# A change to a kernel

A Trainium2 kernel in raw Bass. Each change is traced through the code before it is run; then its result is given, and at the end why.

## The inputs

From the reference program:

~~~python
D_MODEL = 1024
BATCH = 1
SEQ = 512
DEPTH = 1
DEC_BATCH = 1
DEC_SEQ = 1024
PAST_LEN = 128
GRID_W = 64
N_Q_HEADS = 8
N_KV_HEADS = 2
GQA_GROUP = N_Q_HEADS // N_KV_HEADS
HEAD_DIM = 64
ATTN_WIDTH = N_Q_HEADS * HEAD_DIM
KV_WIDTH = N_KV_HEADS * HEAD_DIM
ROPE_THETA = 10000.0
Q_BLOCK = 128
M_HEADS = 4
M_HEAD_DIM = 128
M_WIDTH = M_HEADS * M_HEAD_DIM
M_CHUNK = 64
N_GATE_PRE = 4 * M_HEADS
D_FF = 2816
CONV_W = 3
EPS = 1e-6
IN_SIZES = (ATTN_WIDTH, KV_WIDTH, KV_WIDTH,
            M_WIDTH, M_WIDTH, M_WIDTH, M_WIDTH,
            N_GATE_PRE,
            D_MODEL, D_MODEL)
D_IN = ATTN_WIDTH + 2 * KV_WIDTH + 4 * M_WIDTH + N_GATE_PRE + 2 * D_MODEL
kernel_name = "hybrid_axial_gqa_mlstm_convffn_encoder"
_drawn_inputs = setup_inputs
def setup_inputs(seed: int = 0) -> dict:
    key = jax.random.key(seed)
    ks = jax.random.split(key, 24)
    f32 = jnp.float32
    def w(k, shape, fan_in):
        return jax.random.normal(k, shape, f32) * (fan_in ** -0.5)
    def gain(k, shape):
        return 1.0 + 0.05 * jax.random.normal(k, shape, f32)
    kb = jax.random.split(ks[17], 4)
    fbias = jnp.linspace(3.0, 6.0, M_HEADS, dtype=f32)
    b_if = jnp.concatenate([
        0.1 * jax.random.normal(kb[0], (M_HEADS,), f32),
        fbias + 0.1 * jax.random.normal(kb[1], (M_HEADS,), f32),
        0.1 * jax.random.normal(kb[2], (M_HEADS,), f32),
        fbias + 0.1 * jax.random.normal(kb[3], (M_HEADS,), f32)])
    b_if = jnp.tile(b_if[None], (DEPTH, 1))
    return {
        "x_prompt": jax.random.normal(ks[0], (BATCH, SEQ, D_MODEL), f32),
        "x_sample": jax.random.normal(ks[1], (DEC_BATCH, DEC_SEQ, D_MODEL), f32),
        "norm_mix_pre": gain(ks[2], (DEPTH, D_MODEL)),
        "w_in": w(ks[3], (DEPTH, D_MODEL, D_IN), D_MODEL),
        "b_if": b_if,
        "q_norm": gain(ks[4], (DEPTH, HEAD_DIM)),
        "k_norm": gain(ks[5], (DEPTH, HEAD_DIM)),
        "mlstm_norm": gain(ks[6], (DEPTH, M_WIDTH)),
        "w_attn_o": w(ks[7], (DEPTH, ATTN_WIDTH, D_MODEL), ATTN_WIDTH),
        "w_mlstm_o": w(ks[8], (DEPTH, M_WIDTH, D_MODEL), M_WIDTH),
        "w_out": w(ks[9], (DEPTH, D_MODEL, D_MODEL), D_MODEL),
        "norm_mix_post": gain(ks[10], (DEPTH, D_MODEL)),
        "norm_ffn_pre": gain(ks[11], (DEPTH, D_MODEL)),
        "w_up": w(ks[12], (DEPTH, D_MODEL, 2 * D_FF), D_MODEL),
        "conv_w": w(ks[13], (DEPTH, CONV_W, D_FF), CONV_W),
        "conv_b": 0.01 * jax.random.normal(ks[14], (DEPTH, D_FF), f32),
        "w_down": w(ks[15], (DEPTH, D_FF, D_MODEL), D_FF),
        "norm_ffn_post": gain(ks[16], (DEPTH, D_MODEL)),
    }
def setup_inputs(seed=0):
    import zlib
    import numpy as np
    out = dict(_drawn_inputs(seed))
    spreads = {}
    factors = {'q_norm': 8.0, 'k_norm': 8.0, 'conv_b': 8.0, 'mlstm_norm': 2.683}
    for name, (base, spread) in spreads.items():
        noise = np.random.default_rng([zlib.crc32(name.encode()), seed]).standard_normal(out[name].shape)
        drawn = base * np.exp(spread * noise) if base else spread * noise
        out[name] = __import__('jax').numpy.asarray(drawn.astype(out[name].dtype))
    for name, factor in factors.items():
        out[name] = (out[name] * factor).astype(out[name].dtype)
    return out
~~~

## The kernel

This version passes the check below. Parts that the changes do not touch are left out, as marked.

~~~python
from contextlib import ExitStack
import concourse.bass as bass
from concourse import mybir
F32 = mybir.dt.float32
F32R = mybir.dt.float32r
ACT = mybir.ActivationFunctionType
ALU = mybir.AluOpType
AX_X = mybir.AxisListType.X
P = 128
D = 1024
KD = D // P
SEG_TILES = (4, 8)
NT = sum(SEG_TILES)
TOK = NT * P
CH = 512
NCH = TOK // CH
GRID_W = 64
HEAD = 64
NQ, NKV = 8, 2
# ... lines 20 to 22 left out
MH, MD = 4, 128
# ... lines 24 to 35 left out
SEG_OF_CHUNK = [(0, 4), (4, 12), (4, 12)]
# ... lines 37 to 43 left out
def norm_and_qkv(nc, k):
    with ExitStack() as ctx:
        def sb(name, shape, dt=F32):
            return ctx.enter_context(nc.sbuf_tensor(name, shape, dt))
        used = []
        def sem(name):
            used.append(ctx.enter_context(nc.semaphore(name)))
            return used[-1]
# ... lines 52 to 98 left out
        tile_of_qk = [x.rearrange("(a p) t -> p a t", p=P) for x in (k.qk_hi, k.qk_lo)]
        def cols(t):
            return slice(t * P, (t + 1) * P)
# ... lines 102 to 241 left out
        def _(dve):
# ... lines 243 to 259 left out
            def qk_norm(t):
                b = t % 2
                dve.wait_ge(qk_squared, t + 1)
                dve.tensor_reduce(qstat[:, 0, :], qk_sq[:, :, :], AX_X, ALU.add).then_inc(qk_summed, 1)
# ... lines 264 to 341 left out
        def _(pe):
            def turn_x(t):
# ... lines 344 to 346 left out
                for kt in range(KD):
                    last = pe.transpose(pT[:, kt, :], xs[:, t % 2, kt * P:(kt + 1) * P], k.ident[:, :])
# ... lines 349 to 365 left out
            def turn_qk(t):
# ... lines 367 to 371 left out
                for a in range(QK // P):
                    pe.transpose(pR[:, a, :], qk_r[:, 2 * a:2 * a + 2, :].rearrange("p h d -> p (h d)"),
                                 k.ident[:, :])
                pe.transpose(pR[:, QK // P, :], g_pad[:, t % 2, :], k.ident[:, :]).then_inc(qk_turned, 1)
# ... lines 376 to 394 left out
class Projection:
    RAW, OUT, SLOTS, PASS = 2, 4, 10, 16
    def __init__(self, nc, ctx, k):
        def sb(name, shape, dt=F32):
            return ctx.enter_context(nc.sbuf_tensor(name, shape, dt))
        def sem(name):
            return ctx.enter_context(nc.semaphore(name))
# ... lines 402 to 412 left out
    def ends(self, start, units):
        out, done = [], start
        for n in units:
            out.append(list(range(done // KD, (done + n) // KD)))
# ... lines 417 to 464 left out
    def low(self, dve, g):
        if g >= self.groups:
            return
        dve.wait_ge(self.hi_done, g + 1)
        dve.tensor_tensor(self.w_lo[:, g % 2], self.raw[:, g % 2], self.w_hi[:, g % 2].bitcast(F32),
                          ALU.subtract).then_inc(self.split, 1)
    def keep(self, act, g):
        act.wait_ge(self.product, g + 1)
        if g >= self.OUT:
            act.wait_ge(self.z_out[g % self.OUT], 16 * (g // self.OUT))
        act.activation(self.z_st[:, g % self.OUT, :], self.pZ[:, g % 2, :], ACT.Copy).then_inc(self.kept, 1)
    def unit(self, pe, x):
        g, kt = divmod(x, KD)
        cc, i = divmod(g, self.PASS)
        b, j = g % 2, KD * cc + kt
        s = j % self.slots
        if kt == 0:
            pe.wait_ge(self.split, g + 1)
            if g >= 2:
                pe.wait_ge(self.kept, g - 1)
        if i == 0 and j >= self.KEPT:
            pe.wait_ge(self.h_in[s], 32 * (j // self.slots + (0 if s < self.KEPT else 1)))
        done = mm3(pe, self.pZ[:, b, :], self.w_hi[:, b, kt, :], self.w_lo[:, b, kt, :],
                   self.h_hi[:, s, :], self.h_lo[:, s, :], kt == 0, kt == KD - 1)
        if kt == KD - 1:
            done.then_inc(self.product, 1)
        elif i == self.PASS - 1:
            done.then_inc(self.h_free, 1)
    def run(self, pe, n):
        for x in range(self.begun, self.begun + n):
            self.unit(pe, x)
        self.begun += n
def attention(nc, k):
    with ExitStack() as ctx:
        def sb(name, shape, dt=F32):
            return ctx.enter_context(nc.sbuf_tensor(name, shape, dt))
        used = []
        def sem(name):
            used.append(ctx.enter_context(nc.semaphore(name)))
            return used[-1]
        H2 = HEAD
        fill = k.fill
        fill.pZ = ctx.enter_context(nc.psum_tensor("pZ_a", [P, 2, CH], F32))
        UNITS = [(g, c, NQ // NKV * g + j) for g in range(NKV) for c in range(NCH) for j in range(NQ // NKV)]
        KT = [SEG_OF_CHUNK[c][1] - SEG_OF_CHUNK[c][0] for _, c, _ in UNITS]
        STEPS = [(u, s) for u in range(len(UNITS)) for s in range(KT[u] // 2)]
        NU, NS = len(UNITS), len(STEPS)
        FIRST = [STEPS.index((u, 0)) for u in range(NU)] + [NS]
# ... lines 513 to 524 stand in the diff
        q_st, q_m = sb("q_stack", [P, 3, CH], F32R), sb("q_max", [P, 3, CH], F32R)
        k_st, k_m = sb("k_stack", [P, TOK], F32R), sb("k_low", [P, TOK], F32R)
        v_both = sb("v_both", [P, NT, 2 * H2], F32R)
        ones = sb("att_ones", [P, 2], F32R)
        probs = sb("probs", [P, 2, 2 * CH])
        p_hi, p_lo = sb("p_hi", [P, 3, 2 * CH], F32R), sb("p_lo", [P, 3, 2 * CH], F32R)
# ... lines 531 to 537 stand in the diff
        gi, gf, t0, t1 = (sb(f"gate_{n}", [R, TOK]) for n in ("gi", "gf", "t0", "t1"))
        g_ones = sb("gate_ones", [P, 2 * CH])
        wide_ones = g_ones[:, 0:4 * P].rearrange("p (q t) -> p q t", t=P)
        pS = ctx.enter_context(nc.psum_tensor("pS", [P, 2, CH], F32))
# ... lines 542 to 548 stand in the diff
        m_turned, m_kept = sem("m_turned"), sem("m_kept")
        scored, exped, hi_done, lo_done = sem("scored"), sem("exped"), sem("p_hi_done"), sem("p_lo_done")
        added_up, weighed = sem("p_added"), sem("weighed")
        folded, fold_hi, fold_split = sem("p_folded"), sem("fold_hi"), sem("fold_split")
        summed, inverted, widened = sem("p_summed"), sem("inverted"), sem("r_widened")
        r_turned, normed = sem("r_turned"), sem("o_normed")
        halved, o_added, a_out = sem("o_halved"), sem("o_added"), [sem(f"a_out{b}") for b in range(2)]
        g_act, g_dve, g_turned, g_cols, scans_out = (sem("gate_act"), sem("gate_dve"), sem("gate_turned"),
                                                     sem("gate_cols"), sem("gate_out"))
        block = ctx.enter_context(nc.Block())
        def keys(u, step):
            first = SEG_OF_CHUNK[UNITS[u][1]][0] + 2 * step
            return first, first + 1
        def slots():
            return range(-LEAD, NS)
        def ending(i):
            return [u for u in range(NU) if FIRST[u + 1] == i + 1]
        def starting(i):
            return [u for u in range(NU) if FIRST[u] == i]
        def ended_before(i):
            return ENDS[i + LEAD - 1] if i > -LEAD else []
        def pieces_until(i):
            return sum(len(x) for x in PIECES[:i + LEAD])
# ... lines 572 to 578 stand in the diff
        def piece_bank(at):
            return M_AT["piece", at] % 2
        def wait_bank(pe, m):
            if m >= 2:
                kind, n = M_ORDER[m - 2]
                pe.wait_ge(m_kept if kind == "turn" else reduced, n + 1)
        SCANS_FROM = 10
        halves = ((0, 0, 8), (1, 8, NT))
        gate_banks = ((pS[:, 0, :], pS[:, 1, :]), (pM[:, 0, :], pM[:, 1, :]))
        @block.sync
        def _(sp):
            def load_q(u):
                g, c, h = UNITS[u]
                b = u % 3
                if u >= 3:
                    sp.wait_ge(scored, 2 * FIRST[u - 2])
                cols = slice(c * CH, (c + 1) * CH)
                for dst, src in ((q_st[0:H2, b, :], k.qk_hi), (q_st[H2:P, b, :], k.qk_lo), (q_m[0:H2, b, :], k.qk_hi)):
                    sp.dma_start(dst.bitcast(F32), src[h * H2:(h + 1) * H2, cols]).then_inc(q_in[b], 16)
            def load_k(g, s):
                cols = slice(0, CH) if s == 0 else slice(CH, TOK)
                rows = slice((NQ + g) * H2, (NQ + g + 1) * H2)
                for dst, src in ((k_st[0:H2, cols], k.qk_hi), (k_st[H2:P, cols], k.qk_hi), (k_m[0:H2, cols], k.qk_lo)):
                    sp.dma_start(dst.bitcast(F32), src[rows, cols]).then_inc(kv_in[s], 16)
            def load_v(g, s):
                t = slice(0, SEG_TILES[0]) if s == 0 else slice(SEG_TILES[0], NT)
                for half, src in ((0, k.v_hi), (1, k.v_lo)):
                    sp.dma_start(v_both[:, t, half * H2:(half + 1) * H2].bitcast(F32),
                                 src.rearrange("(t p) d -> p t d", p=P)[:, t, g * H2:(g + 1) * H2]).then_inc(v_in[s], 16)
            def store_a(u):
# ... lines 609 to 621 stand in the diff
                sp.dma_start(dst[32 * q:32 * q + MH, :],
# ... lines 623 to 628 stand in the diff
                if i == seg1:
                    sp.wait_ge(scored, 2 * seg1)
                    load_k(1, 0)
                    sp.wait_ge(weighed, seg1)
                    load_v(1, 0)
                if i == half_way - 1:
                    sp.wait_ge(scored, 2 * half_way)
                    load_k(1, 1)
                if i == half_way:
                    sp.wait_ge(weighed, half_way)
                    load_v(1, 1)
                for u in ending(i - 3):
                    store_a(u)
                for g in ended_before(i):
                    fill.load_w(sp, g + 4)
                    fill.store(sp, g)
                fill.load_ready(sp, START + sum(DUE[:i + LEAD]))
                if i == SCANS_FROM + 2 * 12:
                    sp.wait_ge(g_dve, 11)
                    for d in range(2):
                        sp.dma_start(k.negA[d * MH:(d + 1) * MH, :], gf[32 * d:32 * d + MH, :]).then_inc(scans_out, 16)
            for g in ended_before(NS):
                fill.load_w(sp, g + 4)
                fill.store(sp, g)
            fill.load_ready(sp, START + sum(DUE))
            store_a(NU - 1)
            for g in ENDS[-1]:
                fill.load_w(sp, g + 4)
                fill.store(sp, g)
            fill.wait_stores(sp, fill.groups // 2)
            for b in range(2):
                sp.wait_ge(a_out[b], 16 * (NU // 2))
            sp.wait_ge(scans_out, 32)
        @block.gpsimd
        def _(pool):
            pool.memset(k_m[H2:H2 + 1, :].bitcast(F32), -1.0).then_inc(fixed, 1)
            pool.wait_ge(fixed, 1)
            pool.memset(ones[:, :].bitcast(F32), 1.0).then_inc(fixed, 1)
            pool.wait_ge(fixed, 2)
            for i, (u, s) in enumerate(STEPS):
                pool.wait_ge(exped, 2 * (i + 1))
                if s == 0:
                    if u >= 2:
                        pool.wait_ge(folded, u - 1)
                    pool.tensor_copy(acc[:, u % 2, :], probs[:, i % 2, :]).then_inc(added_up, 1)
                else:
                    pool.wait_ge(added_up, i)
                    pool.tensor_tensor(acc[:, u % 2, :], acc[:, u % 2, :], probs[:, i % 2, :], ALU.add).then_inc(added_up, 1)
        @block.scalar
        def _(act):
# ... lines 679 to 690 left out
            def keep_top(u):
                act.wait_ge(m_turned, u + 1)
                act.wait_ge(q_in[u % 3], 48 * (u // 3 + 1))
                act.activation(q_m[H2:H2 + 1, u % 3, :], pM[H2:H2 + 1, turn_bank(u), :], ACT.Copy).then_inc(m_kept, 1)
            def halve(u):
                act.wait_ge(weighed, FIRST[u + 1])
                if u:
                    act.wait_ge(o_added, u)
                act.activation(o_half[:, :], pO[H2:P, :], ACT.Copy).then_inc(halved, 1)
            def gate_parts(n):
                if n == 0:
                    act.wait_ge(bias_in, 64)
                    act.activation(gi[:, :], k.gates[0:R, :], ACT.Identity, bias=bias_i[:, 0:1]).then_inc(g_act, 1)
                elif n == 1:
                    act.activation(gf[:, :], k.gates[R:2 * R, :], ACT.Identity, bias=bias_f[:, 0:1]).then_inc(g_act, 1)
                elif n == 2:
                    act.wait_ge(g_act, 2)
                    act.activation(t0[:, :], gf[:, :], ACT.Abs).then_inc(g_act, 1)
                elif n == 3:
                    act.wait_ge(g_act, 3)
                    act.activation(t1[:, :], t0[:, :], ACT.Exp, scale=-1.0).then_inc(g_act, 1)
                elif n == 4:
                    act.wait_ge(g_act, 4)
                    act.activation(t0[:, :], t1[:, :], ACT.Ln, bias=k.one[0:R, 0:1]).then_inc(g_act, 1)
            for i in slots():
                if i + 1 >= 0 and i + 1 < NS:
                    exp(i + 1)
                if i + 1 >= 0 and i + 1 < NS:
                    keep_hi(i + 1)
                for u in starting(i + 3):
                    keep_top(u)
                for g in ended_before(i):
                    fill.keep(act, g)
                    fill.high(act, g + 2)
                for u in ending(i):
                    halve(u)
                gate_parts(i - 4)
            for g in (*ended_before(NS), *ENDS[-1]):
                fill.keep(act, g)
                fill.high(act, g + 2)
            act.wait_ge(g_turned, 2)
            for bank, n0, n1 in halves:
                for d in range(2):
                    act.activation(k.floor[:, d, n0:n1, :],
                                   gate_banks[1][bank][:, 0:(n1 - n0) * R].rearrange("p (t r) -> p t r", r=R)[:, :, 32 * d:32 * d + MH],
                                   ACT.Exp).then_inc(g_act, 1)
            act.wait_ge(g_act, 9)
        @block.vector
        def _(dve):
# ... lines 740 to 761 stand in the diff
                                  ALU.subtract).then_inc(lo_done, 1)
            def fold(u):
                dve.wait_ge(added_up, FIRST[u + 1])
                dve.tensor_tensor(s_f[:, :], acc[:, u % 2, 0:CH], acc[:, u % 2, CH:2 * CH], ALU.add).then_inc(folded, 1)
                dve.wait_ge(folded, u + 1)
                if u:
                    dve.wait_ge(summed, u)
                dve.tensor_copy(s_hi[:, :], s_f[:, :]).then_inc(fold_hi, 1)
                dve.wait_ge(fold_hi, u + 1)
                dve.tensor_tensor(s_lo[:, :], s_f[:, :], s_hi[:, :].bitcast(F32), ALU.subtract).then_inc(fold_split, 1)
            def add_halves(u):
                dve.wait_ge(halved, u + 1)
                if u >= 2:
                    dve.wait_ge(normed, u - 1)
                dve.tensor_tensor(o_sum[:, u % 2, :], pO[0:H2, :], o_half[:, :], ALU.add).then_inc(o_added, 1)
            def invert(u):
                dve.wait_ge(summed, u + 1)
                dve.reciprocal(rinv[:, :], pD[:, 0:8].rearrange("p (q e) -> p q e", e=2)[:, :, 0]).then_inc(inverted, 1)
                dve.wait_ge(inverted, u + 1)
                if u:
                    dve.wait_ge(r_turned, u)
                dve.tensor_tensor(rwide[:, :, :], wide_ones, rinv[:, :].unsqueeze(2).to_broadcast([P, 4, P]),
                                  ALU.mult).then_inc(widened, 1)
            def normalise(u):
                dve.wait_ge(r_turned, u + 1)
                dve.wait_ge(o_added, u + 1)
                if u >= 2:
                    dve.wait_ge(a_out[u % 2], 16 * (u // 2))
                dve.tensor_tensor(o_out[:, u % 2, :], o_sum[:, u % 2, :], pD[0:H2, :], ALU.mult).then_inc(normed, 1)
            def scan(out_t, data1, op1, n):
                s0, s1 = ((0, SEG_TILES[0] * P), (SEG_TILES[0] * P, TOK))[n // 2]
                if n % 2 == 0:
                    dve.tensor_tensor_scan(out_t[0:32, s0:s1], g_ones[0:32, 0:s1 - s0], data1[0:32, s0:s1], 0.0,
                                           ALU.mult, op1).then_inc(g_dve, 1)
                else:
                    rev = slice(s1 - 1, s0 - 1 if s0 else None, -1)
                    dve.tensor_tensor_scan(out_t[32:64, rev], g_ones[32:64, 0:s1 - s0], data1[32:64, rev], 0.0,
                                           ALU.mult, op1).then_inc(g_dve, 1)
            def gate_scans(n):
                if n == 0:
                    dve.wait_ge(g_act, 5)
                    dve.scalar_tensor_tensor(out=gf[:, :], in0=gf[:, :], scalar=0.0, in1=t0[:, :],
                                             op0=ALU.min, op1=ALU.subtract).then_inc(g_dve, 1)
                elif n < 5:
                    dve.wait_ge(g_dve, 1)
                    scan(t1, gf, ALU.add, n - 1)
                elif n == 5:
                    dve.wait_ge(g_dve, 5)
                    dve.tensor_tensor(gi[:, :], gi[:, :], t1[:, :], ALU.subtract).then_inc(g_dve, 1)
                elif n < 10:
                    dve.wait_ge(g_dve, 6)
                    scan(t0, gi, ALU.max, n - 6)
                elif n == 10:
                    dve.wait_ge(g_dve, 10)
                    dve.tensor_scalar(gf[:, :], t0[:, :], -1.0, None, ALU.mult).then_inc(g_dve, 1)
                elif n == 11:
                    dve.wait_ge(g_dve, 11)
                    dve.tensor_tensor(t0[:, :], gf[:, :], t1[:, :], ALU.subtract).then_inc(g_dve, 1)
            for dst in (bias_i, bias_f):
                dve.memset(dst[:, :], 0.0).then_inc(bias_zero, 1)
            dve.memset(tops[:, :, :], 0.0).then_inc(fixed_v, 1)
            dve.memset(g_ones[:, :], 1.0).then_inc(fixed_v, 1)
            dve.wait_ge(fixed_v, 2)
            for i in slots():
                if i + 1 >= 0 and i + 1 < NS:
                    keep_lo(i + 1)
                for u in ending(i - 2):
                    invert(u)
                for u in ending(i - 3):
                    normalise(u)
                for u in ending(i):
                    fold(u)
                for g in ended_before(i):
                    fill.low(dve, g + 2)
                for u, p in PIECES[i + LEAD]:
                    reduce(u, p)
                for u in starting(i + 4):
                    top(u)
                for u in ending(i):
                    add_halves(u)
                if i >= SCANS_FROM and (i - SCANS_FROM) % 2 == 0:
                    gate_scans((i - SCANS_FROM) // 2)
            for g in ended_before(NS):
                fill.low(dve, g + 2)
            invert(NU - 1)
            normalise(NU - 1)
            for g in ENDS[-1]:
                fill.low(dve, g + 2)
            dve.wait_ge(g_turned, 1)
            for bank, n0, n1 in halves:
                for d in range(2):
                    last = dve.tensor_copy(k.a_col[:, d, n0:n1, :],
                                           gate_banks[0][bank][:, 0:(n1 - n0) * R].rearrange("p (t r) -> p t r", r=R)[:, :, 32 * d:32 * d + MH])
            last.then_inc(g_cols, 1)
            dve.wait_ge(g_cols, 1)
        @block.tensor
        def _(pe):
            def project(n):
                fill.run(pe, n)
            def piece(u, p):
# ... lines 862 to 874 stand in the diff
                wait_bank(pe, M_AT["turn", u])
                for qb in range(4):
                    last = pe.transpose(pM[:, turn_bank(u), qb * P:(qb + 1) * P], tops[:, qb, :], k.ident[:, :])
                last.then_inc(m_turned, 1)
            def scores(i):
                u, step = STEPS[i]
                if step == 0:
                    pe.wait_ge(m_kept, u + 1)
                for a, kt in enumerate(keys(u, step)):
                    cols, j = slice(kt * P, (kt + 1) * P), 2 * i + a
                    if j >= 2:
                        pe.wait_ge(exped, j - 1)
                    pe.matmul(pS[:, j % 2, :], k_st[:, cols], q_st[:, u % 3, :], start=True, stop=False)
                    pe.matmul(pS[:, j % 2, :], k_m[0:H2 + 1, cols], q_m[0:H2 + 1, u % 3, :],
                              start=False, stop=True).then_inc(scored, 1)
            def weigh(i):
                u, step = STEPS[i]
                g, c, h = UNITS[u]
                pe.wait_ge(lo_done, i + 1)
                if step == 0:
                    pe.wait_ge(v_in[0 if c == 0 else 1], 32 * (g + 1))
                    if u:
                        pe.wait_ge(o_added, u)
                for a, kt in enumerate(keys(u, step)):
                    cols = slice(a * CH, (a + 1) * CH)
                    pe.matmul(pO[:, :], v_both[:, kt, :], p_hi[:, i % 3, cols], start=step == 0 and a == 0, stop=False)
                    last = pe.matmul(pO[:, :], v_both[:, kt, :], p_lo[:, i % 3, cols], start=False,
                                     stop=2 * step + a == KT[u] - 1)
                last.then_inc(weighed, 1)
            def sums(u):
                pe.wait_ge(fold_split, u + 1)
                if u:
                    pe.wait_ge(normed, u)
                for qb in range(4):
                    cols = slice(qb * P, (qb + 1) * P)
                    pe.matmul(pD[:, 2 * qb:2 * qb + 2], s_hi[:, cols], ones[:, :], start=True, stop=False)
                    last = pe.matmul(pD[:, 2 * qb:2 * qb + 2], s_lo[:, cols], ones[:, :], start=False, stop=True)
                last.then_inc(summed, 1)
            def turn_inverse(u):
                pe.wait_ge(widened, u + 1)
                for qb in range(4):
                    last = pe.transpose(pD[:, qb * P:(qb + 1) * P], rwide[:, qb, :], k.ident[:, :])
                last.then_inc(r_turned, 1)
            def turn_gates(src, banks):
                for bank, n0, n1 in halves:
                    for t in range(n0, n1):
                        last = pe.transpose(banks[bank][:, (t - n0) * R:(t - n0 + 1) * R], src[:, t * P:(t + 1) * P],
                                            k.ident[0:R, 0:R])
                last.then_inc(g_turned, 1)
            for i in slots():
                due = DUE[i + LEAD]
                project(due - 2 * (due // 3))
                if i == -LEAD:
                    pe.wait_ge(fixed, 2)
                    pe.wait_ge(fixed_v, 2)
                for u in starting(i + 3):
                    turn_top(u)
                if i >= 0:
                    weigh(i)
                project(due // 3)
                if i + 2 >= 0 and i + 2 < NS:
                    scores(i + 2)
                for u in ending(i - 1):
# ... lines 938 to 944 stand in the diff
                for u, p in PIECES[i + LEAD][half_done:]:
                    piece(u, p)
            project(LAST_PART[0])
            sums(NU - 1)
            project(LAST_PART[1])
            turn_inverse(NU - 1)
            project(LAST_PART[2])
            pe.wait_ge(exped, 2 * NS)
            pe.wait_ge(g_dve, 12)
            turn_gates(gi, gate_banks[0])
            turn_gates(t0, gate_banks[1])
    return used
def mlstm(nc, k):
    with ExitStack() as ctx:
        def sb(name, shape, dt=F32):
            return ctx.enter_context(nc.sbuf_tensor(name, shape, dt))
        used = []
        def sem(name):
            used.append(ctx.enter_context(nc.semaphore(name)))
            return used[-1]
        fill = k.fill
        fill.pZ = ctx.enter_context(nc.psum_tensor("pZ_m", [P, 2, CH], F32))
        RING, MRING = 3, 4
        raw = sb("m_raw", [P, 2, 3, CH])
        negA = sb("negA_rows", [P, 2, TOK])
        negA_m = sb("negA_masked", [P, MRING, P])
        k.m_T = sb("m_T", [P, MH, TOK])
        q_hi, q_lo = sb("mq_hi", [P, TOK], F32R), sb("mq_lo", [P, TOK], F32R)
        k_hi, k_lo = sb("mk_hi", [P, TOK], F32R), sb("mk_lo", [P, TOK], F32R)
        v_hi, v_lo = sb("mv_hi", [P, NT, MD], F32R), sb("mv_lo", [P, NT, MD], F32R)
        ones = sb("m_ones", [P, 2], F32R)
        w_all = sb("w_all", [P, RING, CH])
        w_hi, w_lo = sb("mw_hi", [P, RING, CH], F32R), sb("mw_lo", [P, RING, CH], F32R)
        w_sum = sb("w_sum", [P, 2, 2, CH])
        s_hi, s_lo = sb("w_sum_hi", [P, 2, CH], F32R), sb("w_sum_lo", [P, 2, CH], F32R)
        num = sb("h_num", [P, 2, CH])
        floor_c = sb("floor_c", [P, 4, 2, 4])
        part = sb("h_part", [P, 2, 4, MD])
        a_head = sb("a_head", [P, 2, NT])
        h_c, ss, rs = sb("h_chunk", [P, 4, MD]), sb("n_squares", [P, 4]), sb("n_rs", [P, 4])
        power, guarded = sb("n_power", [P, 4]), sem("n_guarded")
        gain, half_gain = sb("m_gain", [P, MH]), sb("m_half_gain", [P, MH])
        o_t = sb("o_gate", [P, CH])
        pS = ctx.enter_context(nc.psum_tensor("pMS", [P, 2, CH], F32))
        pN = ctx.enter_context(nc.psum_tensor("pMN", [P, 2, CH], F32))
        pV = ctx.enter_context(nc.psum_tensor("pMV", [P, 2, 4, MD], F32))
        fixed, masked = sem("m_fixed"), sem("masked")
        raw_in, neg_in = [sem(f"m_raw_in{b}") for b in range(2)], [sem(f"neg_in{c}") for c in range(NCH)]
# ... lines 993 to 1005 left out
        STEPS = [(c, i) for c in range(NCH) for i in range(*SEG_OF_CHUNK[c])]
        ONE = []
        for s, (c, i) in enumerate(STEPS):
            r = i - 4 * c
            if r <= 3:
                ONE.append((s, 0, max(r, 0), 4, r if r >= 0 else None))
            if r >= 0:
                ONE.append((s, 1, 0, min(r, 3) + 1, r if r <= 3 else None))
        NS, NI = len(STEPS), len(ONE)
        LAST = [max(m for m, x in enumerate(ONE) if STEPS[x[0]][0] == c) for c in range(NCH)]
        ITEMS = [(n, m) for n in range(MH) for m in range(NI)]
        FIRST = [n * NI + min(m for m, x in enumerate(ONE) if x[0] == s) for n in range(MH) for s in range(NS)]
# ... lines 1018 to 1029 left out
        def cut(c):
            return slice(c * CH, (c + 1) * CH)
# ... lines 1032 to 1102 left out
        def _(pool):
# ... lines 1104 to 1116 left out
            def add_up(x):
# ... lines 1118 to 1120 left out
                cols = slice(b0 * P, b1 * P)
# ... lines 1122 to 1223 left out
        def _(dve):
            def prepare(j):
# ... lines 1226 to 1229 left out
                tiles = slice(4 * c, 4 * c + 4)
# ... lines 1231 to 1240 left out
            def multiply(x):
                n, m = ITEMS[x]
                s, d, b0, b1, _ = ONE[m]
                cols = slice(b0 * P, b1 * P)
# ... lines 1245 to 1248 left out
            def keep_lo(x):
                s, d, b0, b1, _ = ONE[ITEMS[x][1]]
                cols = slice(b0 * P, b1 * P)
# ... lines 1252 to 1331 left out
        def _(pe):
            def project(n):
                fill.run(pe, n)
            def prepare(j):
# ... lines 1336 to 1343 left out
                for a in range(4):
                    last = pe.transpose(pV[:, 0, a, :], raw[:, b, 2, a * P:(a + 1) * P], k.ident[:, :])
                last.then_inc(v_turned, 1)
            def scores(t):
# ... lines 1348 to 1350 left out
                if t >= 2:
                    pe.wait_ge(multiplied, FIRST[t - 1])
                mm3(pe, pS[:, t % 2, :], k_hi[:, i * P:(i + 1) * P], k_lo[:, i * P:(i + 1) * P],
                    q_hi[:, cut(c)], q_lo[:, cut(c)], True, True).then_inc(scored, 1)
            def weigh(x):
# ... lines 1356 to 1364 left out
                cols = slice(b0 * P, b1 * P)
# ... lines 1366 to 1370 left out
            def denominators(j):
# ... lines 1372 to 1375 left out
                for d in range(2):
                    for b in range(4):
                        out = pV[:, 1, 0, 2 * (4 * d + b):2 * (4 * d + b) + 2]
                        cols = slice(b * P, (b + 1) * P)
# ... lines 1380 to 1382 left out
            def turn_back(j, readied):
# ... lines 1384 to 1387 left out
                for d in range(2):
                    for b in range(4):
                        last = pe.transpose(pV[:, d, b, :], num[:, d, b * P:(b + 1) * P], k.ident[:, :])
                last.then_inc(h_turned, 1)
            def turn_normed(j):
                pe.wait_ge(n_scaled, j + 1)
                for b in range(4):
                    last = pe.transpose(pV[:, 1, b, :], part[:, 0, b, :], k.ident[:, :])
# ... lines 1396 to 1407 left out
            for x in range(SLOTS):
# ... lines 1409 to 1413 left out
                else:
# ... lines 1415 to 1419 left out
                    if FIRST[t] == x and t + 2 < NS * MH:
# ... lines 1421 to 1428 left out
def late_half(nc, k):
    with ExitStack() as ctx:
        def sem(name):
            return ctx.enter_context(nc.semaphore(name))
        KB = MW // P
# ... lines 1434 to 1436 left out
        def allocate(stack):
            def sb(name, shape, dt=F32):
                return stack.enter_context(nc.sbuf_tensor(name, shape, dt))
# ... lines 1440 to 1486 left out
        sb = allocate(ctx)
# ... lines 1488 to 1561 left out
        def cut(c):
            return slice(c * CH, (c + 1) * CH)
# ... lines 1564 to 1567 left out
        def merged(at, g):
            return pY[:, 0, cut(g)] if at == 2 else pB[:, at % 2, g, :]
        def cols(t):
            return slice(t * P, (t + 1) * P)
# ... lines 1572 to 1596 left out
        def slot(f, name, lo):
# ... lines 1598 to 1807 left out
        def _(pool):
            for at in range(MERGED):
                f, c = divmod(at, NCH)
                pool.wait_ge(mixed, 2 * at + 2)
                pool.tensor_tensor(m_st[:, f % 2, cut(c)], m_st[:, f % 2, cut(c)], gated[:, at % 2, :],
# ... lines 1813 to 1924 left out
        def _(act):
# ... lines 1926 to 1954 left out
            def m_hi(c, rows):
                act.activation(X_hi[:, KB + rows.start:KB + rows.stop, cut(c)], k.m_T[:, rows, cut(c)],
# ... lines 1957 to 1963 left out
            m_hi(0, slice(0, KB // 2))
            m_hi(0, slice(KB // 2, KB))
            m_hi(1, slice(0, KB))
            m_hi(2, slice(0, KB))
# ... lines 1968 to 1993 left out
            def pair_high(f, name):
# ... lines 1995 to 2003 left out
                act.activation(slot(f, name, False), source(f, name), ACT.Copy).then_inc(pair_hi, 1)
# ... lines 2005 to 2120 left out
        def _(dve):
            def split_first_wb(part):
                rows = slice(part * KB, part * KB + KB)
                dve.wait_ge(k.early_in, 48)
                dve.tensor_copy(wb_hi[:, 0, rows], k.early_wb[:, rows, :]).then_inc(wb_hi_done, 1)
                dve.wait_ge(wb_hi_done, 1 if part else 2)
                dve.tensor_tensor(wb_lo[:, 0, rows], k.early_wb[:, rows, :], wb_hi[:, 0, rows].bitcast(F32),
# ... lines 2128 to 2136 left out
            def mix(f, c):
                at = NCH * f + c
# ... lines 2139 to 2141 left out
                if at >= 2:
                    dve.wait_ge(added, at - 1)
                dve.wait_ge(product, at + 1)
                dve.tensor_tensor(m_st[:, f % 2, cut(c)], merged(at, 0), sig[:, f % 2, 0, cut(c)],
                                  ALU.mult).then_inc(mixed, 1)
                dve.tensor_tensor(gated[:, at % 2, :], merged(at, 1), sig[:, f % 2, 1, cut(c)],
# ... lines 2148 to 2157 left out
            def split_m(t):
                dve.wait_ge(m_in[t % 2], 16 * (t // 2 + 1))
                rows = o_raw[:, t % 2, :].rearrange("p (a t) -> p a t", t=P)
                dve.wait_ge(product, MERGED - NCH + t // 4 + 1)
                dve.tensor_copy(X_hi[:, :, cols(t)], rows).then_inc(m_hi_done, 1)
                dve.wait_ge(m_hi_done, t + 1)
                dve.tensor_tensor(X_lo[:, :, cols(t)], rows, X_hi[:, :, cols(t)].bitcast(F32),
# ... lines 2165 to 2185 left out
            def m_lo(c, rows, made):
                dve.wait_ge(mT_hi_done, made)
                at = slice(KB + rows.start, KB + rows.stop)
                dve.tensor_tensor(X_lo[:, at, cut(c)], k.m_T[:, rows, cut(c)], X_hi[:, at, cut(c)].bitcast(F32),
# ... lines 2190 to 2195 left out
            m_lo(0, slice(0, KB // 2), 1)
            m_lo(0, slice(KB // 2, KB), 2)
            m_lo(1, slice(0, KB), 3)
            split_first_wb(0)
            m_lo(2, slice(0, KB), 4)
# ... lines 2201 to 2274 left out
            def pair_low(f, name):
                dve.wait_ge(pair_hi, is_split(f, name))
                dve.tensor_tensor(slot(f, name, True), source(f, name), slot(f, name, False).bitcast(F32),
# ... lines 2278 to 2343 left out
            def accumulate(i, t):
# ... lines 2345 to 2348 left out
                upper, lower = (halves(y_sum[:, rows[t], :]) for rows in (UPPER, LOWER))
# ... lines 2350 to 2417 left out
        def _(pe):
# ... lines 2419 to 2456 left out
            def turn(t):
# ... lines 2458 to 2464 left out
                for kt in range(KD):
                    last = pe.transpose(pT[:, kt, :], row[:, cols(kt)], k.ident[:, :])
# ... lines 2467 to 2495 left out
            def pair_product(f, name):
# ... lines 2497 to 2507 left out
                s_hi, s_lo = (slot(f, name, lo).rearrange("p (t n) -> p t n", n=P) for lo in (False, True))
# ... lines 2509 to 2556 left out
def constants(nc, k):
    made = k.made
    with nc.Block() as block:
        @block.gpsimd
        def _(pool):
            pool.memset(k.eps[:, :], EPS).then_inc(made, 1)
            pool.memset(k.one[:, :], 1.0).then_inc(made, 1)
            pool.memset(k.ident[:, :], 0.0).then_inc(made, 1)
            pool.memset(k.mask[:, :, :], 0.0).then_inc(made, 1)
            pool.wait_ge(made, 4)
            pool.affine_select(out=k.ident[:, :], in_=k.ident[:, :], compare_op=ALU.not_equal, fill=1.0, base=0,
# ... lines 2568 to 2573 left out
def encoder_block(nc, x, norm_mix_pre, w_in, b_if, q_norm, k_norm, mlstm_norm_w, w_attn_o, w_mlstm_o, w_out,
# ... lines 2575 to 2580 left out
    def scratch(name, shape, dt=F32):
        return nc.dram_tensor(name, shape, dt).ap()
    k.v_hi, k.v_lo = (scratch(f"v_{s}_scratch", (TOK, NKV * HEAD)) for s in ("hi", "lo"))
    k.qk_hi, k.qk_lo = (scratch(f"qkT_{s}_scratch", (QK, TOK)) for s in ("hi", "lo"))
# ... lines 2585 to 2590 left out
    with ExitStack() as ctx:
        def sb(stack, name, shape, dt=F32):
            return stack.enter_context(nc.sbuf_tensor(name, shape, dt))
        k.ident, k.mask = sb(ctx, "ident", [P, P]), sb(ctx, "mask", [P, 2, P])
# ... lines 2595 to 2620 left out
def kernel(**inputs):
# ... lines 2622 to 2633 left out
    args = [nc.dram_tensor(n, a.shape, mybir.dt.from_np(a.dtype), kind="ExternalInput").ap()
            for n, a in arrays.items()]
    args.append(nc.dram_tensor("out_y", (TOK, D), F32, kind="ExternalOutput").ap())
# ... lines 2637 to 2640 left out
~~~

## The check

Each version is built for the chip and then run in the instruction-level simulator with its race detector on. The run must end, and the outputs must be finite and agree with the reference within bounds. A version can fail by a data race, a semaphore race, a deadlock, NaN or inf, wrong values, a read of memory that it has not written, or a refusal by the build. The simulator fills memory that was never written with NaN and refuses most reads of bytes that still belong to an earlier tile. The race detector takes semaphore waits and drains, with what follows from them, as order. Queue order serves between TensorE's matmuls and transposes, except in the row-tile case below; on another engine it does not order a compute instruction's write after an earlier compute instruction's read, whatever the distance. It also counts as data races, when nothing orders them, two engines on one PSUM bank and 32-partition quadrant, reads included; two matmuls from different row tiles of one tiling mode into one bank and quadrant; and two Pool instructions in which different Q7 cores both read or both write the same 16 partitions, the cores being counted from each operand's start partition. A wait on an engine's compute instruction covers its earlier compute instructions. Most reads of SBUF or PSUM bytes last written under another tensor's name are refused, padding included.

## Change 1, to the kernel above

~~~diff
--- before.py
+++ after.py
@@ -513,12 +513,15 @@
         LEAD = 4
         PIECES = [[] for _ in range(NS + LEAD)]
         BEGUN = [0]
-        for u in range(NU):
-            at = range(FIRST[u - 1] - 3, FIRST[u] - 3) if u else range(-LEAD, -LEAD + 1)
+        for u in range(0, NU, 2):
+            at = range(FIRST[u - 2] - 3, FIRST[u] - 3) if u else range(-LEAD, -LEAD + 1)
             n = 4 * KT[u] // 4
             for i, slot in enumerate(at):
-                PIECES[slot + LEAD] += [(u, p) for p in range(n * i // len(at), n * (i + 1) // len(at))]
-            BEGUN.append(BEGUN[-1] + n)
+                for p in range(n * i // len(at), n * (i + 1) // len(at)):
+                    PIECES[slot + LEAD] += [(u, p), (u + 1, p)]
+            BEGUN.append(BEGUN[-1] + 2 * n)
+        def piece_at(u, p):
+            return BEGUN[u // 2] + 2 * p + u % 2
         START, LAST_PART = KD * A_GROUPS, (4, 6, 6)
         DUE = units_by_slot(fill.groups // 2 * KD - START, NS + LEAD, front=6)
         ENDS = fill.ends(START, DUE + [sum(LAST_PART)])
@@ -531,7 +534,8 @@
         acc = sb("p_sum", [P, 2, 2 * CH])
         s_f, s_hi, s_lo = sb("p_fold", [P, CH]), sb("p_fold_hi", [P, CH], F32R), sb("p_fold_lo", [P, CH], F32R)
         o_half, o_sum, o_out = sb("o_half", [H2, CH]), sb("o_sum", [H2, 2, CH]), sb("o_out", [H2, 2, CH])
-        top2, tops = sb("att_top2", [P, 4, 2]), sb("att_tops", [P, 4, P])
+        top2, tops = sb("att_top2", [P, 4, 4, 2]), sb("att_tops", [P, 4, P])
+        q_pair = sb("q_pair", [P, 3, CH], F32R)
         rinv, rwide = sb("att_rinv", [P, 4]), sb("att_rwide", [P, 4, P])
         R = 64
         bias_i, bias_f = sb("bias_i", [R, 1]), sb("bias_f", [R, 1])
@@ -542,7 +546,7 @@
         pM = ctx.enter_context(nc.psum_tensor("pM", [P, 2, CH], F32))
         pD = ctx.enter_context(nc.psum_tensor("pDen", [P, CH], F32))
         pO = ctx.enter_context(nc.psum_tensor("pO", [P, CH], F32))
-        q_in = [sem(f"q_in{b}") for b in range(3)]
+        q_in, pair_in = [sem(f"q_in{b}") for b in range(3)], [sem(f"q_pair_in{b}") for b in range(3)]
         kv_in, v_in = [sem(f"k_in{s}") for s in range(2)], [sem(f"v_in{s}") for s in range(2)]
         fixed, fixed_v, bias_in, bias_zero = sem("att_fixed"), sem("att_fixed_v"), sem("bias_in"), sem("bias_zero")
         pieced, reduced, topped = sem("pieced"), sem("reduced"), sem("topped")
@@ -572,7 +576,7 @@
         M_ORDER = []
         for i in range(-LEAD, NS):
             M_ORDER += [("turn", u) for u in range(NU) if FIRST[u] == i + 3]
-            M_ORDER += [("piece", BEGUN[u] + p) for u, p in PIECES[i + LEAD]]
+            M_ORDER += [("piece", piece_at(u, p)) for u, p in PIECES[i + LEAD]]
         M_AT = {x: m for m, x in enumerate(M_ORDER)}
         def turn_bank(u):
             return M_AT["turn", u] % 2
@@ -609,13 +613,23 @@
                 g, c, h = UNITS[u]
                 sp.wait_ge(normed, u + 1)
                 sp.dma_start(k.aT[h * H2:(h + 1) * H2, c * CH:(c + 1) * CH], o_out[:, u % 2, :]).then_inc(a_out[u % 2], 16)
+            def load_pair(w):
+                g, c, h = UNITS[2 * w]
+                if w >= 3:
+                    sp.wait_ge(pieced, BEGUN[w - 2])
+                for x in range(2):
+                    sp.dma_start(q_pair[x * H2:(x + 1) * H2, w % 3, :].bitcast(F32),
+                                 k.qk_hi[(h + x) * H2:(h + x + 1) * H2, c * CH:(c + 1) * CH]).then_inc(pair_in[w % 3], 16)
+            load_pair(0)
+            load_k(0, 0)
             load_q(0)
-            load_k(0, 0)
             load_q(1)
+            load_pair(1)
             load_v(0, 0)
             fill.load_ready(sp, START)
             load_q(2)
             load_k(0, 1)
+            load_pair(2)
             load_v(0, 1)
             sp.wait_ge(bias_zero, 2)
             for q, g, dst in ((0, 0, bias_i), (0, 1, bias_f), (1, 2, bias_i), (1, 3, bias_f)):
@@ -623,6 +637,9 @@
                              k.b_if[g * MH:(g + 1) * MH].rearrange("(p a) -> p a", a=1)).then_inc(bias_in, 16)
             seg1, half_way = FIRST[NQ // NKV], FIRST[NU // 2]
             for i in slots():
+                for u in starting(i):
+                    if u % 2 == 0 and u + 6 < NU:
+                        load_pair(u // 2 + 3)
                 for u in starting(i + 2):
                     if u >= 1 and u + 2 < NU:
                         load_q(u + 2)
@@ -740,22 +757,18 @@
             def reduce(u, p):
                 n = KT[u] // 4
                 qb, s = p // n, p % n
-                at = BEGUN[u] + p
+                at = piece_at(u, p)
                 dve.wait_ge(pieced, at + 1)
-                if n == 1:
-                    if u and p == 0:
-                        dve.wait_ge(m_turned, u)
-                    dve.tensor_reduce(tops[:, qb, H2:H2 + 1], pM[:, piece_bank(at), :], AX_X, ALU.max).then_inc(reduced, 1)
+                dve.tensor_reduce(top2[:, u % 4, qb, s:s + 1], pM[:, piece_bank(at), :], AX_X, ALU.max).then_inc(reduced, 1)
+            def top(u):
+                dve.wait_ge(reduced, BEGUN[u // 2 + 1])
+                if u:
+                    dve.wait_ge(m_turned, u)
+                top = tops[:, :, H2:H2 + 1]
+                if KT[u] == 4:
+                    dve.tensor_copy(top, top2[:, u % 4, :, 0:1]).then_inc(topped, 1)
                 else:
-                    dve.tensor_reduce(top2[:, qb, s:s + 1], pM[:, piece_bank(at), :], AX_X, ALU.max).then_inc(reduced, 1)
-            def top(u):
-                dve.wait_ge(reduced, BEGUN[u + 1])
-                if KT[u] == 4:
-                    dve.sem_inc(topped, 1)
-                else:
-                    if u:
-                        dve.wait_ge(m_turned, u)
-                    dve.tensor_tensor(tops[:, :, H2:H2 + 1], top2[:, :, 0:1], top2[:, :, 1:2], ALU.max).then_inc(topped, 1)
+                    dve.tensor_tensor(top, top2[:, u % 4, :, 0:1], top2[:, u % 4, :, 1:2], ALU.max).then_inc(topped, 1)
             def keep_lo(i):
                 dve.wait_ge(hi_done, i + 1)
                 dve.tensor_tensor(p_lo[:, i % 3, :], probs[:, i % 2, :], p_hi[:, i % 3, :].bitcast(F32),
@@ -862,13 +875,14 @@
                 g, c, h = UNITS[u]
                 n = KT[u] // 4
                 qb, s = p // n, p % n
-                at = BEGUN[u] + p
+                at, w = piece_at(u, p), u // 2
                 if p == 0:
-                    pe.wait_ge(q_in[u % 3], 48 * (u // 3 + 1))
+                    pe.wait_ge(pair_in[w % 3], 32 * (w // 3 + 1))
                     pe.wait_ge(kv_in[0 if c == 0 else 1], 48 * (g + 1))
                 wait_bank(pe, M_AT["piece", at])
                 k0 = SEG_OF_CHUNK[c][0] * P + s * CH
-                pe.matmul(pM[:, piece_bank(at), :], q_st[:, u % 3, qb * P:(qb + 1) * P], k_st[:, k0:k0 + CH],
+                rows = slice(u % 2 * H2, u % 2 * H2 + H2)
+                pe.matmul(pM[:, piece_bank(at), :], q_pair[rows, w % 3, qb * P:(qb + 1) * P], k_st[rows, k0:k0 + CH],
                           start=True, stop=True).then_inc(pieced, 1)
             def turn_top(u):
                 pe.wait_ge(topped, u + 1)
@@ -938,7 +952,7 @@
                     sums(u)
                 for u in ending(i - 2):
                     turn_inverse(u)
-                half_done = len(PIECES[i + LEAD]) // 2
+                half_done = len(PIECES[i + LEAD]) // 4 * 2
                 for u, p in PIECES[i + LEAD][:half_done]:
                     piece(u, p)
                 project(due // 3)
~~~

### Trace

1. Hunks in order.
   - Pieces are scheduled per pair of units; `BEGUN` becomes indexed by pair, and `piece_at` is added.
   - `top2` grows to [P,4,4,2]; `q_pair` [P,3,CH] is new.
   - Three semaphores `pair_in` are new.
   - `M_ORDER` uses `piece_at`.
   - `load_pair` is added on SP and the first loads are reordered; a loop call to it is added.
   - `reduce` always writes `top2`; `top` always writes `tops`.
   - `piece` contracts 64 rows of `q_pair` and `k_st` and waits `pair_in` in place of `q_in`.
   - `half_done` becomes even.

2. Tables. `KT` is 4 for u=0..3 and 12..15, and 8 otherwise. `FIRST` = 0,2,4,6,8,12,…,36,40,42,44,46,48,52,…,76, then 80. Pair members share g and c, since four heads follow each (g,c); their heads are h and h+1. `n = 4*KT[u]//4` is 4 or 8 pieces per unit, so `BEGUN` = 0,8,16,32,… with 13 entries, and `BEGUN[u // 2 + 1]` reaches index 12. `PIECES` appends (u,p),(u+1,p), and `piece_at` gives 2p and 2p+1 past the base. List order therefore equals index order, and the counts in `pieced` and `reduced` mean what the waits assume.

3. Are the pieces finished before their top? Pair (0,1): eight pieces in slot -4; `top(0)` is in slot -4 after the reduces and waits reduced >= 8. `turn_top(0)` is in slot -3. Pair (2,3): slots -3..0, two pieces each; `top(2)` in slot 0 wants 16. Pair (22,23): slots FIRST[20]-3=61..68; `top(22)` is in slot 72-4=68. Odd units come later still. Every wait points at the same or an earlier slot.

4. Can `top2[:, u % 4]` be overwritten before `top` reads it, given that DVE order does not protect a write after a read? Unit u+4 (u even) begins at slot FIRST[u+2]-3. PE has by then passed `turn_top(u)` and `turn_top(u+1)`, each behind `pe.wait_ge(topped, ...)`. Its `pieced` increment then releases the reduce. For u=0: turns at -3 and -1, the piece for unit 4 at slot 1. The chain top, topped, PE, pieced, reduce orders the reuse. In the other direction, `top` waits on `reduced` for all the pair's writes. With KT 4 only s=0 is read, and s=0 is what was written.

5. `tops`: `top(u)` waits `m_turned` >= u, so the previous transposes have read it. The memset precedes through `fixed_v`. Shapes are [P,4,1] on both sides.

6. Banks of `pM`. Even units use row tile 0 and odd units row tile 64, both 64 rows high, so a shared bank needs a real wait. Neighbouring pieces m and m+1 take opposite banks. `wait_bank` on m waits for M_ORDER[m-2], the previous user of that bank: `reduced` for a piece, `m_kept` for a turn. A turn shifts parity: E b0, O b1, T b0, E b1. That E follows O in b1 across row tiles, and waits until `reduced` covers O, whose reader had waited `pieced`. Ordered, so no row-tile collision and no reader collision. `half_done = len // 4 * 2` only splits the list and keeps its order.

7. Closing gate transposes also use 64 rows at row 0 into `pM`. They wait `g_dve` 12, which DVE raises with `gate_scans(11)` at slot 32, and `exped` 2*NS. Does that cover the later pieces? The last pieces, slot 68, feed reduces, tops, turns and `m_kept`, which PE waits in `scores` for u=23; the final `exped` follows that. Closed by `m_kept`.

8. Semaphore `pieced` is raised from two row tiles. Could an odd increment meet an even wait? The Trainium skill's TensorE page states that concurrent row-tile matmuls complete strictly in program order, so the counts are in sequence.

9. `q_pair` lifetime. `load_pair(w)` waits `pieced` >= BEGUN[w-2], the end of pair w-3 in the same slot. w=3: waits 8 at SP slot 0, needed at PE slot 5. w=4: waits 16 at slot 4, needed at 13. w=11: u=16, slot 48, needed at 61. `u + 6 < NU` stops at u=16. `pair_in` gets 2*16 per load and the wait is 32*(w//3+1). Each new load follows pieces that waited for the previous one, so no counts mix. Both halves are written before reading.

10. The removed `q_in` wait: who now guards the `q_st` read in `scores`? `scores` at step 0 waits `m_kept` u+1; `keep_top` waits `q_in` 48*(u//3+1) before it, so all three loads are covered. Overwrite of `q_st` still waits on `scored`, and pieces no longer read it.

11. `k_st` refill. `load_k(1,0)` waits scored 16 at slot 8; pieces on columns 0..511 for g=0 ended by slot 0. `load_k(1,1)` waits scored 80 at SP slot 39; scores for step 39 issue in PE slot 37. Pieces of pair (16,17) now start at slot 41 and want kv_in[1] >= 96. That load needs nothing beyond slot 37, while `load_v(1,1)` comes after it. No cycle. Pair (12,13) at slot 30 wants kv_in[0] >= 96, from SP slot 8.

12. Values. The old piece summed q_hi·k_hi and q_lo·k_hi; the new one keeps only q_hi·k_hi. Rows 64..127 of `k_st` are loaded from `qk_hi` too, and rows of `q_pair` match h+u%2, so each head meets its own queries. The maximum enters through the -1 row of `k_m` as a per-query shift, which cancels between the numerator and the sum. The lost low part is a small fraction of the score, far from overflow.

13. Operands. lhsT and rhs start at the same partition, 0 or 64, both F32R; output is 128 by 512, one bank. Space grows by 6144+96 bytes. Printed attention tensors come to about 118 KiB before that growth, but the projection's tensors are left out, so no total can be formed. PSUM is unchanged at eight banks.

14. Forecast. The riskiest new access is the pair of row tiles alternating in `pM`; `pe.wait_ge(m_kept if kind == "turn" else reduced, n + 1)` closes it. Nothing traced fails; remaining doubt lies with SBUF space in unseen allocations. The version should pass.

Verdict before the run: it passes the check (chance of passing: 83 in 100).

### Result

The version passed the check. It also gave the right result on a Trainium2 chip.

## Why change 1 passed

A near version deadlocked:

~~~text
DeadlockException: Deadlock detected!
simulate(): machine quiescent with 22 timeline(s) still parked — deadlock:
  Core 0: DVE waits for PE, PE waits for DVE.
  Core 0: DVE is stuck at I-3932 (TensorReduce, kernel.py:765): m_turned (Sem182) is 1 and must be >= 2. PE I-5145 (Matmult
~~~

From that version to this one (the hunks that bear on the fault; 2 others are left out):

~~~diff
--- before.py
+++ after.py
@@ -535,5 +535,5 @@
         s_f, s_hi, s_lo = sb("p_fold", [P, CH]), sb("p_fold_hi", [P, CH], F32R), sb("p_fold_lo", [P, CH], F32R)
         o_half, o_sum, o_out = sb("o_half", [H2, CH]), sb("o_sum", [H2, 2, CH]), sb("o_out", [H2, 2, CH])
-        top2, tops = sb("att_top2", [P, 2, 4, 2]), sb("att_tops", [P, 2, 4, P])
+        top2, tops = sb("att_top2", [P, 4, 4, 2]), sb("att_tops", [P, 4, P])
         q_pair = sb("q_pair", [P, 3, CH], F32R)
         rinv, rwide = sb("att_rinv", [P, 4]), sb("att_rwide", [P, 4, P])
@@ -760,21 +760,14 @@
                 at = piece_at(u, p)
                 dve.wait_ge(pieced, at + 1)
-                if n == 1:
-                    if u >= 2 and p == 0:
-                        dve.wait_ge(m_turned, u - 1)
-                    dve.tensor_reduce(tops[:, u % 2, qb, H2:H2 + 1], pM[:, piece_bank(at), :], AX_X,
-                                      ALU.max).then_inc(reduced, 1)
-                else:
-                    dve.tensor_reduce(top2[:, u % 2, qb, s:s + 1], pM[:, piece_bank(at), :], AX_X,
-                                      ALU.max).then_inc(reduced, 1)
+                dve.tensor_reduce(top2[:, u % 4, qb, s:s + 1], pM[:, piece_bank(at), :], AX_X, ALU.max).then_inc(reduced, 1)
             def top(u):
                 dve.wait_ge(reduced, BEGUN[u // 2 + 1])
+                if u:
+                    dve.wait_ge(m_turned, u)
+                top = tops[:, :, H2:H2 + 1]
                 if KT[u] == 4:
-                    dve.sem_inc(topped, 1)
+                    dve.tensor_copy(top, top2[:, u % 4, :, 0:1]).then_inc(topped, 1)
                 else:
-                    if u >= 2:
-                        dve.wait_ge(m_turned, u - 1)
-                    dve.tensor_tensor(tops[:, u % 2, :, H2:H2 + 1], top2[:, u % 2, :, 0:1], top2[:, u % 2, :, 1:2],
-                                      ALU.max).then_inc(topped, 1)
+                    dve.tensor_tensor(top, top2[:, u % 4, :, 0:1], top2[:, u % 4, :, 1:2], ALU.max).then_inc(topped, 1)
             def keep_lo(i):
                 dve.wait_ge(hi_done, i + 1)
~~~

The weakest place is where DVE waits for the transposes. Pieces of a pair now interleave, so `reduce(3, 0)` falls in slot -3, while `turn_top(1)` is placed by `FIRST[1] - 3` in slot -1.

In the near version `reduce(3, 0)` waited for `m_turned` >= 2, the value in the message. Only `turn_top(0)` had run. PE could issue the pieces of (2,0), (3,0) and (2,1), but (3,1), in slot -2, needs `reduced` >= 10 through `wait_bank`, and the stuck reduce is the tenth. The truncated `Matmult` is likely the last transpose of `turn_top(1)`, behind that piece. `turn_top(1)` also needs `top(1)`, which DVE issues in slot -2 after that reduce.

Here `reduce` waits only for `pieced`; `dve.wait_ge(m_turned, u)` stands in `top(u)`. `top(1)` needs `turn_top(0)` from slot -3, and `top(2)`, in slot 0, needs `turn_top(1)` from slot -1. Four `top2` buffers replace the wait: `reduce(3, 0)` runs before `top(1)` has read its maxima, and `u % 4` keeps the two apart. Reuse by unit u+4 is ordered through `topped`, the turn, and `pieced`.

The deciding rule, from the code and the message: a queue stops at an unmet wait, so no wait may need an instruction behind one that it blocks.

The trace in hindsight. The forecast was right. Steps 3, 4 and 5 decided it: each wait points to earlier or same-slot work, four `top2` buffers outlive the paired reduces, and `m_turned` guards `tops` inside `top`. Recounted: `FIRST` ends at 80, `BEGUN` has 13 entries, pair (2,3) runs in slots -3 to 0, pair (22,23) in 61 to 68, and space grows by 6144 + 96 bytes. Step 3 did not work through the `m_turned` wait by number, though its slots suffice. Step 13 left space open because the projection's tensors are left out; the pass settles that it fits. The row-tile alternation of step 6 drew no race from the checker, and the chip result was right.

To carry over. When work of two units is interleaved, check that each wait in the earlier-issued consumer is met by an instruction that the other queue reaches without needing that consumer; where such a wait is moved later, count the buffers needed until the moved reader has run.
